# A change to a kernel

A Trainium2 kernel in Tile for eight cores. Each change is traced through the code before it is run; then its result is given, and at the end why.

## The inputs

From the reference program:

~~~python
D_MODEL = 1024
BATCH = 1
SEQ = 512
DEPTH = 1
CHUNK = 64
H_A = 8
D_A = 64
H_I = 4
D_I = 64
TOPK_MAX = 256
SPARSE_Q_BLOCK = 32
H_B = 4
D_B = 64
DENSE_Q_BLOCK = 128
D_FF = ((8 * D_MODEL + 3 * 256 - 1) // (3 * 256)) * 256
RMS_EPS = 1e-6
MASK_VALUE = -1e30
W_QA = H_A * D_A
W_KA = H_A * D_A
W_VA = H_A * D_A
W_QB = H_B * 2 * D_B
W_KB = H_B * 2 * D_B
W_VB = H_B * 2 * D_B
W_QI = H_I * D_I
W_KI = D_I
W_WI = H_I
W_G = 2 * D_MODEL
_WIDTHS = [W_QA, W_KA, W_VA, W_QB, W_KB, W_VB, W_QI, W_KI, W_WI, W_G]
SPLITS = [int(v) for v in np.cumsum(_WIDTHS)[:-1]]
W_IN = int(sum(_WIDTHS))
kernel_name = 'hybrid_dsa_diffattn_gated_block'
_drawn_inputs = setup_float32
def setup_float32(seed: int = 0) -> dict:
    key = jax.random.key(0)
    ks = jax.random.split(key, 24)
    f32 = jnp.float32
    def w(k, shape, fan_in, gain=1.0):
        return jax.random.normal(k, shape, f32) * (gain * fan_in ** -0.5)
    def g(k, n):
        return 1.0 + 0.02 * jax.random.normal(k, (DEPTH, n), f32)
    return {
        'x': jax.random.normal(ks[0], (BATCH, SEQ, D_MODEL), f32),
        'c': jax.random.normal(ks[1], (BATCH, D_MODEL), f32),
        'w_ada': w(ks[2], (DEPTH, D_MODEL, 6 * D_MODEL), D_MODEL, 0.5),
        'b_ada': 0.02 * jax.random.normal(ks[3], (DEPTH, 6 * D_MODEL), f32),
        'norm1_g': g(ks[4], D_MODEL),
        'w_in': w(ks[5], (DEPTH, D_MODEL, W_IN), D_MODEL),
        'qn_a': g(ks[6], D_A),
        'kn_a': g(ks[7], D_A),
        'qn_b': g(ks[8], D_B),
        'kn_b': g(ks[9], D_B),
        'lam_q1': 0.1 * jax.random.normal(ks[10], (DEPTH, D_B), f32),
        'lam_k1': 0.1 * jax.random.normal(ks[11], (DEPTH, D_B), f32),
        'lam_q2': 0.1 * jax.random.normal(ks[12], (DEPTH, D_B), f32),
        'lam_k2': 0.1 * jax.random.normal(ks[13], (DEPTH, D_B), f32),
        'subln_g': g(ks[14], 2 * D_B),
        'w_up_a': w(ks[15], (DEPTH, H_A * D_A, D_MODEL), H_A * D_A),
        'w_up_b': w(ks[16], (DEPTH, H_B * 2 * D_B, D_MODEL), H_B * 2 * D_B),
        'w_o': w(ks[17], (DEPTH, D_MODEL, D_MODEL), D_MODEL),
        'norm2_g': g(ks[18], D_MODEL),
        'w_ff1': w(ks[19], (DEPTH, D_MODEL, D_FF), D_MODEL),
        'w_ff3': w(ks[20], (DEPTH, D_MODEL, D_FF), D_MODEL),
        'w_ff2': w(ks[21], (DEPTH, D_FF, D_MODEL), D_FF),
    }
def setup_float32(seed=0):
    import zlib
    import numpy as np
    out = dict(_drawn_inputs(seed))
    spreads = {}
    factors = {'norm1_g': 4.969,
     'qn_a': 8.0,
     'kn_a': 8.0,
     'qn_b': 8.0,
     'kn_b': 8.0,
     'lam_q1': 200.0,
     'lam_k1': 2.677,
     'lam_q2': 47.8,
     'lam_k2': 8.863,
     'subln_g': 24.622,
     'norm2_g': 8.0}
    for name, (base, spread) in spreads.items():
        noise = np.random.default_rng([zlib.crc32(name.encode()), seed]).standard_normal(out[name].shape)
        drawn = base * np.exp(spread * noise) if base else spread * noise
        out[name] = __import__('jax').numpy.asarray(drawn.astype(out[name].dtype))
    for name, factor in factors.items():
        out[name] = (out[name] * factor).astype(out[name].dtype)
    return out
def setup_inputs():
    return {k: jnp.asarray(v).astype(jnp.bfloat16) for k, v in setup_float32(0).items()}
~~~

## The kernel

This version passes the check below.

~~~python
from contextlib import ExitStack
import numpy as np
import concourse.bass as bass
from concourse import mybir
from concourse.masks import make_identity
DT = mybir.dt
BF = DT.bfloat16
F32 = DT.float32
FR = DT.float32r
ALU = mybir.AluOpType
AF = mybir.ActivationFunctionType
AX = mybir.AxisListType
GROUPS = [list(range(8))]
PERM = (0, 2, 1, 3, 4, 6, 5, 7)
EIGHT = ("core_a", "core_b", "hbm")
def input_shard_spec():
    return {
        "w_ff1": (None, None, EIGHT),
        "w_ff3": (None, None, EIGHT),
        "w_ff2": (None, EIGHT, None),
    }
def kernel(tc, ins, outs):
    nc = tc.nc
    pid = nc.partition_id()
    V, A, G, T, S_ = nc.vector, nc.scalar, nc.gpsimd, nc.tensor, nc.sync
    p_idx = np.arange(128)[:, None]
    x_idx = np.arange(512)[None, :]
    own = np.arange(512)[:, None]
    dist_np = (-np.abs(own - x_idx) + np.where(x_idx // 64 <= own // 64, 0.0, -1e30)).astype(np.float32)
    strip_d = -np.abs(p_idx + 384 - x_idx).astype(np.float32)
    strip_m = np.where(x_idx // 64 <= 6 + p_idx // 64, 0.0, -1e30).astype(np.float32)
    strip_np = (strip_d + strip_m).astype(np.float32)
    adm_np = np.where(np.arange(512)[None, :] < 64 * (np.arange(8)[:, None] + 1), 0.0, -1e38).astype(np.float32)
    slope_np = (2.0 ** (-2.0 * (np.arange(8) // 2 + 1)))[:, None].astype(np.float32)
    slopea_np = np.stack([2.0 ** -(2.0 * np.arange(4) + 1 + (p // 64)) for p in range(128)]).astype(np.float32)
    strip_t = nc.inline_tensor(strip_np, name="strip_tab")
    adm_t = nc.inline_tensor(adm_np, name="adm_tab")
    slope_t = nc.inline_tensor(slope_np, name="slope_tab")
    slopea_t = nc.inline_tensor(slopea_np, name="slopea_tab")
    dist_t = nc.inline_tensor(dist_np, name="dist_tab")
    w_in = ins["w_in"][0].rearrange("(k p) n -> p k n", p=128)
    w_ada = ins["w_ada"][0].rearrange("(k p) n -> p k n", p=128)
    x_in = ins["x"][0]
    b_ada = ins["b_ada"][0]
    def after(inst, earlier):
        tc.add_manual_dep(
            inst.ins, earlier.ins.name,
            mybir.DependencyInfo(mybir.DependencyClass.Sync, mybir.DependencyReason.DATA),
            reason="load behind the exchange",
        )
    with ExitStack() as es:
        sb = es.enter_context(tc.sbuf_pool(name="sb", bufs=1))
        ps = es.enter_context(tc.psum_pool(name="ps", bufs=4))
        es.enter_context(tc.manual_schedule())
        def st(shape, dt, name, tag=None):
            return sb.tile(shape, dt, name=name, tag=tag or name)
        def bank(name="a", dt=F32, cols=512):
            return ps.tile([128, cols], dt, name=name, tag=name, bufs={"a": 3, "s": 4, "w": 1}[name])
        def coll(outs_, sems=1):
            return tc.collective(replica_groups=GROUPS, shared_outs=outs_, sems=sems)
        def colload(eng, name, src, n):
            t = st([128, n], BF, name)
            eng.dma_start(out=t[:], in_=src.rearrange("(k p) -> p k", p=128))
            return t
        xo = st([64, 1024], BF, "xo", "scw")
        S_.dma_start(out=xo[:], in_=x_in[bass.ds(pid * 64, 64), :])
        ccol = colload(A, "ccol", ins["c"][0], 8)
        bcol1 = colload(A, "bcol1", b_ada[bass.ds(pid * 256, 256)], 2)
        wada1 = st([128, 8, 256], BF, "wada1", "C2")
        S_.dma_start(out=wada1[:], in_=w_ada[:, :, bass.ds(pid * 256, 256)])
        A.preload_act_table_set("natural_log_exp_and_others")
        widx = st([128, 8, 324], BF, "widx", "W1")
        S_.dma_start(out=widx[:], in_=w_in[:, :, 3072:3396])
        g1col = colload(A, "g1col", ins["norm1_g"][0], 8)
        slopea = st([128, 5], F32, "slopea")
        A.dma_start(out=slopea[:, 0:4], in_=slopea_t[:, :])
        A.dma_start(out=slopea[:, 4:5], in_=slope_t[bass.ds(pid, 1), :].to_broadcast([128, 1]))
        wsrc = st([128, 512], BF, "wsrc")
        G.memset(wsrc[:], 0.0)
        def warm_pe(n, tag="w"):
            pw = bank(tag)
            for _ in range(n):
                T.matmul(pw[:], lhsT=wsrc[:, 0:128], rhs=wsrc[:], start=True, stop=True)
        def opened(tag, cols=512):
            pz = bank(tag)
            T.matmul(pz[:, 0:cols], lhsT=wsrc[:, 0:128], rhs=wsrc[:, 0:cols], start=True, stop=False)
            return pz
        def modmm(wt, nb, tag="a"):
            pm = bank(tag)
            for j in range(nb):
                for k in range(8):
                    T.matmul(pm[:, 2 * j:2 * j + 2], lhsT=wt(k)[:, 128 * j:128 * j + 128], rhs=cs2[:, k, :], start=(k == 0), stop=(k == 7))
            return pm
        def modsum(pm, nb, mloc, bcol):
            V.tensor_reduce(out=mloc[:, 0:nb], in_=pm[:, 0:2 * nb].rearrange("p (j t) -> p j t", t=2), op=ALU.add, axis=AX.X)
            return V.tensor_add(mloc[:, 0:nb], mloc[:, 0:nb], bcol[:])
        def hilo(rs, n, p, name):
            hi = st([p, n], BF, name + "hi")
            V.tensor_copy(hi[:], rs)
            hif = st([p, n], F32, name + "hif")
            V.tensor_copy(hif[:], hi[:])
            lo = st([p, n], F32, name + "lo")
            V.tensor_sub(lo[:], rs, hif[:])
            return hif, lo
        warm_pe(8)
        idb = st([128, 128], BF, "idb")
        make_identity(nc, idb[:])
        epsc = st([128, 1], F32, "epsc")
        V.memset(epsc[:], 1e-6)
        eps16 = st([128, 1], F32, "eps16")
        V.memset(eps16[:], 1e-6 * 2.0 ** -68)
        sat = st([128, 1], F32, "sat")
        V.memset(sat[:], 40.0)
        ones_f = st([128, 128], F32, "ones_f")
        V.memset(ones_f[:], 1.0)
        bd = [st([128, 128], F32, f"bd{j}") for j in range(2)]
        for j in range(2):
            V.memset(bd[j][:], 0.0)
        blk_f = st([128, 128], F32, "blk_f")
        V.memset(blk_f[:], 0.0)
        V.memset(blk_f[0:64, 0:64], 1.0)
        V.memset(blk_f[64:128, 64:128], 1.0)
        ss2f = st([128, 2], F32, "ss2f")
        V.memset(ss2f[:], 0.0)
        zer = st([64, 128], F32, "zer")
        V.memset(zer[:], 0.0)
        ii = st([128, 64], BF, "ii")
        V.tensor_add(ii[:], idb[:, 0:64], idb[:, 64:128])
        iif = st([128, 64], F32, "iif")
        V.tensor_copy(iif[:], ii[:])
        bb = st([128, 128], F32, "bb")
        for j in range(2):
            V.tensor_copy(bb[:, 64 * j:64 * j + 64], ii[:])
        dup = [st([128, 128], BF, f"dup{h}") for h in range(2)]
        for h in range(2):
            V.memset(dup[h][:], 0.0)
            V.tensor_copy(dup[h][64 * h:64 * h + 64, :], bb[64 * h:64 * h + 64, :])
        idr = st([128, 128], FR, "idr")
        V.tensor_copy(idr[:], idb[:])
        ones_r = st([128, 128], FR, "ones_r")
        V.tensor_copy(ones_r[:], ones_f[:])
        blk_r = st([128, 128], FR, "blk_r")
        V.tensor_copy(blk_r[:], blk_f[:])
        qz = st([64, 4, 2, 2, 64], FR, "qz")
        for u in range(2):
            G.tensor_copy(qz[:, :, u, 1 - u, :], zer[:].rearrange("p (a b) -> p a b", a=2)[:, 0:1, :].to_broadcast([64, 4, 64]))
        cen = st([128, 8], F32, "cen")
        V.tensor_scalar(out=cen[:], in0=ccol[:], scalar1=-1.0, scalar2=80.0, op0=ALU.mult, op1=ALU.min)
        A.activation(out=cen[:], in_=cen[:], func=AF.Exp)
        V.tensor_scalar(out=cen[:], in0=cen[:], scalar1=1.0, scalar2=None, op0=ALU.add)
        csf = st([128, 8], F32, "csf")
        V.reciprocal(out=csf[:], in_=cen[:])
        V.tensor_mul(csf[:], csf[:], ccol[:])
        cs2 = st([128, 8, 2], BF, "cs2")
        V.tensor_copy(cs2[:, :, 0], csf[:])
        V.tensor_sub(cs2[:, :, 1], csf[:], cs2[:, :, 0])
        sq_a = st([64, 1024], BF, "sq_a", "D2")
        sso = st([64, 1], F32, "sso")
        A.activation(out=sq_a[:], in_=xo[:], func=AF.Square, accum_out=sso[:])
        lno = st([64, 1], F32, "lno")
        A.activation(out=lno[:], in_=sso[:], func=AF.Ln, scale=1.0 / 1024, bias=epsc[0:64, :])
        rso = st([64, 1], F32, "rso")
        A.activation(out=rso[:], in_=lno[:], func=AF.Exp, scale=-0.5)
        mall1 = st([128, 8, 2], F32, "mall1")
        rall1 = st([64, 8, 1], F32, "rall1")
        mloc1 = st([128, 2], F32, "mloc1")
        warm_pe(3)
        with coll([mall1[:], rall1[:]], sems=2) as cc:
            incr = cc.remote_dma_broadcast_einops(rall1[:], rso[:], remote_sem=cc.sems[1], repeat="R p f -> S p R f")
            ohl = hilo(rso[:], 1, 64, "o")
            dgo = st([64, 2, 64], BF, "dgo")
            for u in range(2):
                V.tensor_scalar(out=dgo[:, u, :], in0=idb[0:64, 0:64], scalar1=ohl[u][:, 0:1], scalar2=None, op0=ALU.mult)
            pm1 = modmm(lambda k: wada1[:, k, :], 2)
            pxo = bank()
            for k in range(8):
                for u in range(2):
                    T.matmul(pxo[:, 64 * k:64 * k + 64], lhsT=xo[:, 128 * k:128 * k + 128], rhs=dgo[:, u, :], start=(u == 0), stop=(u == 1))
            pxt = bank("s", BF, 1024)
            for k in range(8):
                T.transpose(pxt[:, 64 * k:64 * k + 64], xo[:, 128 * PERM[k]:128 * PERM[k] + 128], idb[0:64, 0:64])
            gate0 = modsum(pm1, 2, mloc1, bcol1)
            inc = cc.remote_dma_broadcast_einops(mall1[:], mloc1[:], remote_sem=cc.sems[0], repeat="R p f -> S p R f")
            warm_pe(16)
            widxr = st([128, 8, 388], FR, "widxr", "B4")
            A.copy(out=widxr[:, 4:8, 0:320], in_=widx[:, 4:8, 0:320])
            xownT = st([128, 8, 64], BF, "xownT")
            A.copy(out=xownT[:].rearrange("p a b -> p (a b)"), in_=pxt[:, 0:512])
            cc.wait_inc(cc.sems[0], inc, acquire=[mall1[:]])
            G.tensor_copy(widxr[:, 0:4, 0:320], widx[:, 0:4, 0:320])
            G.tensor_copy(widxr[:, :, 320:384], widx[:, :, 256:320])
            G.tensor_copy(widxr[:, :, 384:388], widx[:, :, 320:324])
            cc.wait_inc(cc.sems[1], incr, acquire=[rall1[:]])
        xt = st([128, 4, 1024], BF, "xt", "B1")
        for t in range(4):
            d = S_.dma_start(out=xt[:, t, :], in_=x_in[128 * t:128 * t + 128, :])
            if t == 0:
                after(d, gate0)
        wqk = st([128, 8, 4, 64], BF, "wqk", "W2")
        for j, base in enumerate((0, 1536, 512, 2048)):
            S_.dma_start(out=wqk[:, :, j, :], in_=w_in[:, :, bass.ds(pid * 64 + base, 64)])
        gq = st([128, 2], BF, "gq")
        for i, (lo_, nm) in enumerate(((0, "qn_a"), (64, "qn_b"), (0, "kn_a"), (64, "kn_b"))):
            S_.dma_start(out=gq[lo_:lo_ + 64, i // 2:i // 2 + 1], in_=ins[nm][0].unsqueeze(1))
        admt = st([128, 256], F32, "admt")
        for h in range(2):
            S_.dma_start(out=admt[64 * h:64 * h + 64, :], in_=adm_t[bass.ds(pid, 1), 256 * h:256 * h + 256].to_broadcast([64, 256]))
        m1 = mall1[:].rearrange("p r j -> p (r j)")
        a1 = st([128, 8], F32, "a1")
        V.scalar_tensor_tensor(out=a1[:], in0=m1[:, 8:16], scalar=1.0, in1=g1col[:], op0=ALU.add, op1=ALU.mult)
        hl = st([128, 8, 2, 64], FR, "hl", "gt")
        hof = st([128, 8, 64], F32, "hof", "E0")
        pI = bank()
        for q in range(2):
            sl_ = slice(4 * q, 4 * q + 4)
            V.tensor_mul(hof[:, sl_, :], pxo[:, 256 * q:256 * q + 256].rearrange("p (k r) -> p k r", k=4), a1[:, sl_].unsqueeze(2).to_broadcast([128, 4, 64]))
            V.tensor_add(hof[:, sl_, :], hof[:, sl_, :], m1[:, sl_].unsqueeze(2).to_broadcast([128, 4, 64]))
            A.copy(out=hl[:, sl_, 0, :], in_=hof[:, sl_, :])
        for q in range(2):
            sl_ = slice(4 * q, 4 * q + 4)
            V.tensor_sub(hl[:, sl_, 1, :], hof[:, sl_, :], hl[:, sl_, 0, :])
        for k in range(8):
            T.matmul(pI[:, 0:388], lhsT=hl[:, k, :, :].rearrange("p a b -> p (a b)"), rhs=widxr[:, k, :], start=(k == 0), stop=(k == 7))
        rall = st([128, 4], F32, "rall")
        V.tensor_copy(rall[0:64, :], rall1[:, 0:8:2, 0])
        V.tensor_copy(rall[64:128, :], rall1[:, 1:8:2, 0])
        xhl = hilo(rall[:], 4, 128, "x")
        dgx = st([128, 4, 2, 128], BF, "dgx")
        for t in range(4):
            A.activation(out=dgx[:, t, 0, :], in_=idb[:], func=AF.Copy, scale=xhl[0][:, t:t + 1])
            V.tensor_scalar(out=dgx[:, t, 1, :], in0=idb[:], scalar1=xhl[1][:, t:t + 1], scalar2=None, op0=ALU.mult)
        dgs = []
        for j in range(5):
            d_ = st([128, 128], FR, f"dgs{j}")
            A.activation(out=d_[:], in_=idb[:], func=AF.Copy, scale=slopea[:, j:j + 1])
            dgs.append(d_)
        hr = st([128, 8, 512], FR, "hr", "B5")
        hbs = [st([128, 4, 512], BF, f"hb{q}", f"X{q}") for q in range(2)]
        hb = [hbs[k // 4][:, k % 4, :] for k in range(8)]
        pxs = {}
        def xmm(k):
            px = bank("s")
            for t in range(4):
                for u in range(2):
                    T.matmul(px[:, 128 * t:128 * t + 128], lhsT=xt[:, t, 128 * k:128 * k + 128], rhs=dgx[:, t, u, :], start=(u == 0), stop=(u == 1))
            pxs[k] = px
        def xev(k, act):
            if act:
                A.activation(out=hr[:, k, :], in_=pxs[k][:], func=AF.Identity, scale=a1[:, k:k + 1], bias=m1[:, k:k + 1])
            else:
                V.tensor_scalar(out=hr[:, k, :], in0=pxs[k][:], scalar1=a1[:, k:k + 1], scalar2=m1[:, k:k + 1], op0=ALU.mult, op1=ALU.add)
        wqkr = st([128, 8, 256], FR, "wqkr", "B7")
        kall = st([128, 8, 64], F32, "kall", "D3")
        with coll([kall[:]]) as cc:
            rowI = st([128, 388], F32, "rowI", "E1")
            V.tensor_copy(rowI[:, 256:388], pI[:, 256:388])
            A.copy(out=rowI[:, 0:256], in_=pI[:, 0:256])
            pK = bank()
            T.matmul(pK[:, 0:64], lhsT=rowI[:, 256:384], rhs=iif[:], start=True, stop=True)
            kio = st([128, 64], F32, "kio")
            gate1 = V.tensor_copy(kio[:], pK[:, 0:64])
            pT = bank()
            pT2 = bank("w")
            for j in range(2):
                T.matmul((pT, pT2)[j][:, 0:64], lhsT=rowI[:, 128 * j:128 * j + 128], rhs=iif[:], start=True, stop=True)
            T.matmul(pT[:, 192:196], lhsT=bb[:], rhs=rowI[:, 384:388], start=True, stop=True)
            inc = cc.remote_dma_broadcast_einops(kall[:], kio[:], remote_sem=cc.sems[0], repeat="R p f -> S p R f")
            for j in range(2):
                for h in range(2):
                    blk = slice(64 * h, 64 * h + 64)
                    if j == 0:
                        V.tensor_copy(bd[j][blk, blk], pT[blk, 0:64])
                    else:
                        A.copy(out=bd[j][blk, blk], in_=pT2[blk, 0:64])
            wcol = st([128, 2], F32, "wcol")
            V.tensor_copy(wcol[0:64, :], pT[0:64, 192:196:2])
            V.tensor_copy(wcol[64:128, :], pT[64:128, 193:196:2])
            swt = [st([128, 64], F32, f"swt{j}") for j in range(2)]
            for j in range(2):
                V.tensor_scalar(out=swt[j][:], in0=iif[:], scalar1=wcol[:, j:j + 1], scalar2=None, op0=ALU.mult)
            for k in range(2):
                xmm(k)
                xev(k, k % 2 == 0)
            cc.wait_inc(cc.sems[0], inc, acquire=[kall[:]])
        G.tensor_copy(wqkr[:], wqk[:].rearrange("p k a b -> p k (a b)"))
        wv = st([128, 8, 192], BF, "wv")
        d = S_.dma_start(out=wv[:, :, 0:64], in_=w_in[:, :, bass.ds(pid * 64 + 1024, 64)])
        after(d, gate1)
        S_.dma_start(out=wv[:, :, 64:192], in_=w_in[:, :, bass.ds((pid // 2) * 128 + 2560, 128)])
        strips = st([128, 512], F32, "strips", "ptb")
        S_.dma_start(out=strips[:], in_=strip_t[:, :])
        wg = st([128, 8, 2, 128], BF, "wg")
        for xx in range(2):
            for h in range(2):
                S_.dma_start(out=wg[:, 4 * h:4 * h + 4, xx, :], in_=w_in[:, 4 * h:4 * h + 4, bass.ds(pid * 128 + (3396 + 1024 * xx), 128)])
        dist = st([128, 512], F32, "dist", "D1")
        for h in range(2):
            S_.dma_start(out=dist[64 * h:64 * h + 64, :], in_=dist_t[bass.ds(pid * 64, 64), :])
        wada2 = [st([128, 4, 512], BF, f"wada2{h}", f"Y{h}") for h in range(2)]
        for h in range(2):
            for k in range(4):
                S_.dma_start(out=wada2[h][:, k, :], in_=w_ada[:, 4 * h + k, bass.ds(pid * 512 + 2048, 512)])
        bcol2 = colload(S_, "bcol2", b_ada[bass.ds(pid * 512 + 2048, 512)], 4)
        g2col = colload(S_, "g2col", ins["norm2_g"][0], 8)
        lamv = st([128, 4, 64], BF, "lamv")
        for j, nm in enumerate(("lam_q1", "lam_k1", "lam_q2", "lam_k2")):
            S_.dma_start(out=lamv[:, j, :], in_=ins[nm][0:1, :].to_broadcast([128, 64]))
        sgcol = st([128, 1], BF, "sgcol")
        S_.dma_start(out=sgcol[:], in_=ins["subln_g"][0].unsqueeze(1))
        rel = [st([128, 512], F32, f"rel{j}", f"rel{j}") for j in range(2)]
        for j in range(2):
            pl = bank()
            T.matmul(pl[:], lhsT=bd[j][:], rhs=kall[:].rearrange("p a b -> p (a b)"), start=True, stop=True)
            if j == 0:
                A.activation(out=rel[j][:], in_=pl[:], func=AF.Relu)
            else:
                V.tensor_scalar(out=rel[j][:], in0=pl[:], scalar1=0.0, scalar2=None, op0=ALU.max)
        psc = bank()
        for j in range(2):
            for h in range(2):
                T.matmul(psc[64 * h:64 * h + 64, 0:256], lhsT=swt[j][:], rhs=rel[j][:, 256 * h:256 * h + 256], start=(j == 0), stop=(j == 1))
        sc0 = st([128, 256], F32, "sc0")
        scw = st([128, 256], F32, "scw", "scw")
        V.tensor_add(sc0[:], psc[:, 0:256], admt[:])
        for k in range(2, 8):
            xmm(k)
            xev(k, True)
        for k in range(8):
            G.tensor_copy(hb[k], hr[:, k, :])
        m8 = st([128, 16, 8], F32, "m8")
        rounds = iter(range(16))
        def topk(n):
            for _ in range(n):
                r = next(rounds)
                src = sc0 if r == 0 else scw
                V.max(out=m8[:, r, :], in_=src[:])
                if r < 15:
                    V.match_replace(out=scw[:], in_to_replace=m8[:, r, :], in_values=src[:], imm_value=-3.4e38)
        gqf = st([128, 2], F32, "gqf")
        V.tensor_scalar(out=gqf[:, 0:1], in0=gq[:, 0:1], scalar1=0.125, scalar2=None, op0=ALU.mult)
        V.tensor_copy(gqf[:, 1:2], gq[:, 1:2])
        strip = st([128, 512], FR, "strip")
        G.tensor_copy(strip[:], strips[:])
        topk(10)
        qkn = [st([128, 512], FR, f"qkn{j}") for j in range(2)]
        pqs = {}
        rsq = [st([128, 512], F32, f"rsq{j}") for j in range(2)]
        sqq = [st([128, 512], FR, f"sqq{j}") for j in range(2)]
        for j in (1, 0):
            pqs[j] = bank()
            for k in range(8):
                T.matmul(pqs[j][:], lhsT=wqkr[:, k, 128 * j:128 * j + 128], rhs=hr[:, k, :], start=(k == 0), stop=(k == 7))
            A.activation(out=sqq[j][:], in_=pqs[j][:], func=AF.Square)
        def qknorm(j):
            pms = bank("w")
            T.matmul(pms[:], lhsT=blk_r[:], rhs=sqq[j][:], start=True, stop=True)
            A.activation(out=rsq[j][:], in_=pms[:], func=AF.Ln, scale=1.0 / 64, bias=epsc[:])
            A.activation(out=rsq[j][:], in_=rsq[j][:], func=AF.Exp, scale=-0.5)
            return V.scalar_tensor_tensor(out=qkn[j][:], in0=pqs[j][:], scalar=gqf[:, j:j + 1], in1=rsq[j][:], op0=ALU.mult, op1=ALU.mult)
        sg = st([128, 8, 2, 64], BF, "sg")
        pgs = {}
        gths = {}
        def gatemm(xx):
            pgs[xx] = bank()
            for k in range(8):
                T.matmul(pgs[xx][:], lhsT=wg[:, k, xx, :], rhs=hb[k], start=(k == 0), stop=(k == 7))
        def gateact(xx):
            th = st([128, 512], F32, f"th{xx}", f"E{xx}")
            A.activation(out=th[:], in_=pgs[xx][:], func=AF.Exp, scale=-1.0)
            G.tensor_scalar(out=th[:], in0=th[:], scalar1=2.0 ** 57, scalar2=None, op0=ALU.min)
            gths[xx] = th
        def gateact2(xx):
            th = gths[xx]
            A.activation(out=th[:], in_=th[:], func=AF.Ln, bias=1.0)
            A.activation(out=sg[:, :, xx, :], in_=th[:].rearrange("p (a b) -> p a b", a=8), func=AF.Exp, scale=-1.0)
        vt = st([128, 4, 192], BF, "vt")
        def vproj(t):
            pv = bank()
            for k in range(8):
                T.matmul(pv[:, 0:192], lhsT=hb[k][:, 128 * t:128 * t + 128], rhs=wv[:, k, :], start=(k == 0), stop=(k == 7))
            A.copy(out=vt[:, t, :], in_=pv[:, 0:192])
        qknorm(1)
        vproj(0)
        gate2 = qknorm(0)
        for t in range(1, 4):
            vproj(t)
        wupb = [st([128, 2, 1024], BF, f"wupb{q}", f"Z{q}") for q in range(2)]
        wupa = st([128, 4, 1024], BF, "wupa", "B4")
        wo = st([128, 8, 1024], BF, "wo", "B5")
        for w, nm, nk in (((lambda k: wupb[k // 2][:, k % 2, :]), "w_up_b", 4), ((lambda k: wupa[:, k, :]), "w_up_a", 4), ((lambda k: wo[:, k, :]), "w_o", 8)):
            for k in range(nk):
                for h in range(2):
                    d = S_.dma_start(out=w(k)[:, 512 * h:512 * h + 512], in_=ins[nm][0, 128 * k:128 * k + 128, 512 * h:512 * h + 512])
                    if nm == "w_up_b" and k == 0 and h == 0:
                        after(d, gate2)
        wf1 = st([128, 8, 352], BF, "wf1", "W1")
        wf3 = st([128, 8, 352], BF, "wf3")
        for q in ((0, 4), (2, 6)):
            for k in q:
                for w, nm in ((wf1, "w_ff1"), (wf3, "w_ff3")):
                    S_.dma_start(out=w[:, k:k + 2, :], in_=ins[nm][0, 128 * k:128 * k + 256, :].rearrange("(k p) n -> p k n", p=128))
        wf2 = st([128, 3, 1024], BF, "wf2", "W2")
        for h in range(2):
            for b in range(3):
                m = 128 if b < 2 else 96
                S_.dma_start(out=wf2[0:m, b, 512 * h:512 * h + 512], in_=ins["w_ff2"][0, 128 * b:128 * b + m, 512 * h:512 * h + 512])
        qrc = st([64, 8, 64], FR, "qrc")
        kra = st([64, 8, 512], FR, "kra", "B1")
        vall = st([128, 4, 8, 64], BF, "vall")
        rcvb = st([128, 8, 64], BF, "rcvb")
        m2t = st([128, 8, 4], F32, "m2t")
        grc = st([128, 8, 128], BF, "grc")
        with coll([qrc[:], kra[:], vall[:], rcvb[:], m2t[:], grc[:]], sems=5) as cc:
            incq = cc.remote_dma_broadcast_einops(qrc[:], qkn[0][0:64, :].rearrange("p (s f) -> p s f", s=8), remote_sem=cc.sems[0], rearrange="R p S f -> S p R f")
            incq += cc.remote_dma_broadcast_einops(kra[:], qkn[1][0:64, :], remote_sem=cc.sems[0], repeat="R p f -> S p R f")
            negm = st([128, 4], F32, "negm")
            sums = st([128, 4], F32, "sums")
            rs = st([128, 4], F32, "rs")
            pes = []
            pSs = {}
            def bscore(i):
                n = 128 * (i + 1)
                pSs[i] = bank("s")
                T.matmul(pSs[i][:, 0:n], lhsT=qkn[0][64:128, 128 * i:128 * i + 128], rhs=qkn[1][64:128, 0:n], start=True, stop=False)
                T.matmul(pSs[i][:, 0:n], lhsT=dgs[4][:], rhs=strip[:, 384 - 128 * i:512], start=False, stop=True)
            def bmax(i):
                n = 128 * (i + 1)
                V.tensor_reduce(out=negm[:, i:i + 1], in_=pSs[i][:, 0:n], op=ALU.max, axis=AX.X, negate=True)
                pe = st([128, n], BF, f"p{i}")
                A.activation(out=pe[:], in_=pSs[i][:, 0:n], func=AF.Exp, bias=negm[:, i:i + 1], accum_out=sums[:, i:i + 1])
                pes.append(pe)
            for i in range(4):
                bscore(i)
            incv = cc.remote_dma_broadcast_einops(vall[:], vt[:, :, 0:64], remote_sem=cc.sems[4], repeat="R p t f -> S p t R f")
            gatemm(0)
            lpr = st([128, 2, 64], F32, "lpr")
            lsum = st([128, 2], F32, "lsum")
            G.tensor_mul(lpr[:], lamv[:, 0:4:2, :], lamv[:, 1:4:2, :])
            distr = st([128, 512], FR, "distr", "sqq0")
            G.tensor_copy(distr[:], dist[:])
            topk(1)
            for i in range(4):
                bmax(i)
            cc.wait_inc(cc.sems[0], incq, acquire=[qrc[:], kra[:]])
            for u in range(2):
                G.tensor_copy(qz[:, :, u, u, :], qrc[:, u:8:2, :])
            gateact(0)
            V.tensor_reduce(out=lsum[:], in_=lpr[:], op=ALU.add, axis=AX.X)
            topk(2)
            V.reciprocal(out=rs[:], in_=sums[:])
            topk(3)
            warm_pe(4)
            pts = [bank("s") for _ in range(4)]
            for i in range(4):
                dg = st([128, 128], BF, f"dg{i}")
                A.activation(out=dg[:], in_=idb[:], func=AF.Copy, scale=rs[:, i:i + 1])
                for jj in range(i + 1):
                    T.matmul(pts[jj][:, 128 * i:128 * i + 128], lhsT=pes[i][:, 128 * jj:128 * jj + 128], rhs=dg[:], start=True, stop=True)
            lex = st([128, 2], F32, "lex")
            A.activation(out=lex[:], in_=lsum[:], func=AF.Exp)
            ptb = st([128, 4, 512], BF, "ptb", "ptb")
            for jj in range(4):
                A.copy(out=ptb[:, jj, 128 * jj:512], in_=pts[jj][:, 128 * jj:512])
            gatemm(1)
            gateact(1)
            gateact2(0)
            po = bank()
            for jj in range(4):
                T.matmul(po[:, 128 * jj:512], lhsT=vt[:, jj, 64:192], rhs=ptb[:, jj, 128 * jj:512], start=(jj == 0), stop=(jj == 3))
            snd = st([128, 8, 64], BF, "snd")
            A.copy(out=snd[:].rearrange("p a b -> p (a b)"), in_=po[:])
            gateact2(1)
            incb = cc.remote_dma_broadcast_einops(rcvb[:], snd[:], remote_sem=cc.sems[1], rearrange="R p S f -> S p R f")
            cc.wait_inc(cc.sems[4], incv, acquire=[vall[:]])
            psA = [bank("s") for _ in range(4)]
            for j in range(4):
                for u in range(2):
                    T.matmul(psA[j][:], lhsT=qz[:, j, u, :, :].rearrange("p a b -> p (a b)"), rhs=kra[:, 2 * j + u, :], start=(u == 0), stop=False)
                T.matmul(psA[j][:], lhsT=dgs[j][:], rhs=distr[:], start=False, stop=False)
            mv = m8[:].rearrange("p a b -> p (a b)")
            sw = st([128, 128], F32, "sw")
            V.tensor_copy(sw[0:64, :], mv[64:128, :])
            V.tensor_copy(sw[64:128, :], mv[0:64, :])
            uns = st([128, 128], F32, "uns")
            V.tensor_tensor(out=uns[64:128, :], in0=mv[64:128, :], in1=sw[64:128, ::-1], op=ALU.is_le)
            V.tensor_tensor(out=uns[0:64, :], in0=mv[0:64, :], in1=sw[0:64, ::-1], op=ALU.is_lt)
            V.scalar_tensor_tensor(out=uns[:], in0=uns[:], scalar=2.5e38, in1=mv, op0=ALU.mult, op1=ALU.add)
            thr = st([128, 1], F32, "thr")
            V.tensor_reduce(out=thr[:], in_=uns[:], op=ALU.min, axis=AX.X)
            eq = st([128, 256], F32, "eq")
            V.tensor_scalar(out=eq[:], in0=sc0[:], scalar1=thr[:, 0:1], scalar2=None, op0=ALU.is_equal)
            nt = st([128, 1], F32, "nt")
            V.tensor_scalar(out=sw[:], in0=uns[:], scalar1=thr[:, 0:1], scalar2=0.0, op0=ALU.is_equal, op1=ALU.add, accum_out=nt[:])
            cum = st([128, 256], F32, "cum")
            V.tensor_tensor_scan(out=cum[:], data0=eq[:], data1=eq[:], initial=0.0, op0=ALU.add, op1=ALU.max)
            V.scalar_tensor_tensor(out=cum[:], in0=cum[:], scalar=nt[:, 0:1], in1=eq[:], op0=ALU.is_le, op1=ALU.mult)
            V.scalar_tensor_tensor(out=cum[:], in0=sc0[:], scalar=thr[:, 0:1], in1=cum[:], op0=ALU.is_gt, op1=ALU.add)
            msk = st([128, 256], BF, "msk")
            V.tensor_scalar(out=msk[:], in0=cum[:], scalar1=-1.0, scalar2=1e30, op0=ALU.add, op1=ALU.mult)
            negA = st([128, 4], F32, "negA")
            sumA = st([128, 4], F32, "sumA")
            rsA = st([128, 4], F32, "rsA")
            for j in range(4):
                for h in range(2):
                    T.matmul(psA[j][:, 256 * h:256 * h + 256], lhsT=dup[h][:], rhs=msk[:], start=False, stop=(h == 1))
            peA, ptA = [], []
            def amax(j):
                V.tensor_reduce(out=negA[:, j:j + 1], in_=psA[j][:], op=ALU.max, axis=AX.X, negate=True)
            def aexp(j):
                pe = st([128, 512], BF, f"pa{j}", f"p{j}")
                A.activation(out=pe[:], in_=psA[j][:], func=AF.Exp, bias=negA[:, j:j + 1], accum_out=sumA[:, j:j + 1])
                peA.append(pe)
            def atr(j):
                V.reciprocal(out=rsA[:, j:j + 1], in_=sumA[:, j:j + 1])
                dg = st([128, 128], BF, f"dga{j}", f"dg{j}")
                V.tensor_scalar(out=dg[:], in0=idb[:], scalar1=rsA[:, j:j + 1], scalar2=None, op0=ALU.mult)
                ptp = bank("s")
                for jj in range(4):
                    T.matmul(ptp[:, 128 * jj:128 * jj + 128], lhsT=peA[j][:, 128 * jj:128 * jj + 128], rhs=dg[:], start=True, stop=True)
                pta = st([128, 4, 128], BF, f"pta{j}")
                ptA.append((ptp, pta))
            def aev(j, act):
                ptp, pta = ptA[j]
                if act:
                    A.copy(out=pta[:].rearrange("p a b -> p (a b)"), in_=ptp[:])
                else:
                    V.tensor_copy(pta[:].rearrange("p a b -> p (a b)"), ptp[:])
                for jj in range(4):
                    T.matmul(poA[j // 2][:, 128 * (j % 2):128 * (j % 2) + 128], lhsT=vall[:, jj, 2 * j:2 * j + 2, :].rearrange("p a b -> p (a b)"), rhs=pta[:, jj, :], start=(jj == 0), stop=(jj == 3))
            pm2 = modmm(lambda k: wada2[k // 4][:, k % 4, :], 4, "w")
            for j in range(4):
                amax(j)
                aexp(j)
            incg = cc.remote_dma_broadcast_einops(grc[:], sg[:].rearrange("p c a b -> p c (a b)"), remote_sem=cc.sems[3], rearrange="R p S f -> S p R f")
            cc.wait_inc(cc.sems[1], incb, acquire=[rcvb[:]])
            ob = st([128, 4, 64], F32, "ob")
            obf = ob[:].rearrange("p a b -> p (a b)")
            nlam = st([128, 1], F32, "nlam")
            V.tensor_sub(nlam[:], lex[:, 1:2], lex[:, 0:1])
            V.tensor_scalar(out=nlam[:], in0=nlam[:], scalar1=-(0.8 - 0.6), scalar2=None, op0=ALU.add)
            V.scalar_tensor_tensor(out=ob[:], in0=rcvb[:, 1:8:2, :], scalar=nlam[:, 0:1], in1=rcvb[:, 0:8:2, :], op0=ALU.mult, op1=ALU.add)
            oab = st([128, 256], F32, "oab")
            V.tensor_scalar(out=oab[:], in0=obf, scalar1=2.0 ** 65, scalar2=-(2.0 ** 65), op0=ALU.min, op1=ALU.max)
            osq = st([128, 256], FR, "osq")
            A.activation(out=osq[:], in_=oab[:], func=AF.Square, scale=2.0 ** -34)
            for j in range(4):
                atr(j)
            sgf = st([128, 1], F32, "sgf")
            V.tensor_scalar(out=sgf[:], in0=sgcol[:], scalar1=0.8 * 2.0 ** -34, scalar2=None, op0=ALU.mult)
            pss = bank()
            T.matmul(pss[:, 0:256], lhsT=ones_r[:], rhs=osq[:], start=True, stop=True)
            poA = [bank(), bank()]
            aev(0, False)
            aev(1, True)
            rkp = st([128, 256], F32, "rkp")
            A.activation(out=rkp[:], in_=pss[:, 0:256], func=AF.Ln, scale=1.0 / 128, bias=eps16[:])
            A.activation(out=rkp[:], in_=rkp[:], func=AF.Exp, scale=-0.5)
            aev(2, False)
            aev(3, True)
            V.scalar_tensor_tensor(out=rkp[:], in0=pss[:, 0:256], scalar=2.0 ** 60, in1=rkp[:], op0=ALU.is_lt, op1=ALU.mult)
            yb = st([128, 4, 64], BF, "yb")
            V.scalar_tensor_tensor(out=yb[:].rearrange("p a b -> p (a b)"), in0=obf, scalar=sgf[:, 0:1], in1=rkp[:], op0=ALU.mult, op1=ALU.mult)
            mloc2 = st([128, 4], F32, "mloc2")
            modsum(pm2, 4, mloc2, bcol2)
            incm = cc.remote_dma_broadcast_einops(m2t[:], mloc2[:], remote_sem=cc.sems[2], repeat="R p f -> S p R f")
            cc.wait_inc(cc.sems[2], incm, acquire=[m2t[:]])
            cc.wait_inc(cc.sems[3], incg, acquire=[grc[:]])
        m2 = m2t[:].rearrange("p r j -> p (r j)")
        a2 = st([128, 8], F32, "a2")
        G.tensor_scalar(out=a2[:], in0=m2[:, 16:24], scalar1=1.0, scalar2=None, op0=ALU.add)
        G.tensor_mul(a2[:], a2[:], g2col[:])
        def up(w, y, pu):
            for k, c in [(k, c) for k in range(2) for c in range(8)] + [(k, c) for c in range(8) for k in (2, 3)]:
                if True:
                    T.matmul(pu[:, 64 * c:64 * c + 64], lhsT=w(k)[:, 128 * c:128 * c + 128], rhs=y[:, k, :], start=False, stop=(k == 3 and c == 7))
        pub = opened("a")
        pua = opened("s")
        pout = [opened("s", 256), opened("s", 256)]
        up(lambda k: wupb[k // 2][:, k % 2, :], yb, pub)
        mgb = st([128, 8, 64], F32, "mgb")
        yap = st([128, 4, 64], BF, "yap")
        for u in range(2):
            pov = poA[u][:, 0:256].rearrange("p (j w r) -> p j w r", j=2, w=2)
            for w in range(2):
                dst = yap[64 * w:64 * w + 64, 2 * u:2 * u + 2, :]
                if u == 0:
                    A.copy(out=dst, in_=pov[64 * w:64 * w + 64, :, w, :])
                else:
                    V.tensor_copy(dst, pov[64 * w:64 * w + 64, :, w, :])
        V.tensor_mul(mgb[:], pub[:].rearrange("p (a b) -> p a b", a=8), grc[:, :, 64:128])
        up(lambda k: wupa[:, k, :], yap, pua)
        mga = st([128, 8, 64], F32, "mga")
        mg = st([128, 8, 64], BF, "mg")
        for q in range(2):
            sl_ = slice(4 * q, 4 * q + 4)
            V.tensor_mul(mga[:, sl_, :], pua[:, 256 * q:256 * q + 256].rearrange("p (a b) -> p a b", a=4), grc[:, sl_, 0:64])
            V.tensor_add(mg[:, sl_, :], mga[:, sl_, :], mgb[:, sl_, :])
            for ps_ in range(8):
                for k in range(4 * q, 4 * q + 4):
                    T.matmul(pout[ps_ // 4][:, 64 * (ps_ % 4):64 * (ps_ % 4) + 64], lhsT=wo[:, k, 128 * PERM[ps_]:128 * PERM[ps_] + 128], rhs=mg[:, k, :], start=False, stop=(k == 7 and ps_ % 4 == 3))
        x2 = st([128, 8, 64], FR, "x2")
        sqx2 = st([128, 8, 64], FR, "sqx2", "D2")
        pss2 = bank()
        for q in range(2):
            for ps_ in range(4 * q, 4 * q + 4):
                V.scalar_tensor_tensor(out=x2[:, ps_, :], in0=pout[q][:, 64 * (ps_ % 4):64 * (ps_ % 4) + 64], scalar=m2[:, PERM[ps_]:PERM[ps_] + 1], in1=xownT[:, ps_, :], op0=ALU.mult, op1=ALU.add)
            A.activation(out=sqx2[:, 4 * q:4 * q + 4, :], in_=x2[:, 4 * q:4 * q + 4, :], func=AF.Square)
            for ps_ in range(4 * q, 4 * q + 4):
                T.matmul(pss2[:, 0:64], lhsT=ones_r[:], rhs=sqx2[:, ps_, :], start=(ps_ == 0), stop=(ps_ == 7))
        rs2 = st([128, 64], F32, "rs2")
        A.activation(out=rs2[:], in_=pss2[:, 0:64], func=AF.Ln, scale=1.0 / 1024, bias=epsc[:])
        A.activation(out=rs2[:], in_=rs2[:], func=AF.Exp, scale=-0.5)
        h2f = st([128, 8, 64], F32, "h2f")
        h2s = st([128, 8, 64], BF, "h2s")
        h2a = [st([128, 2, 8, 128], BF, f"h2a{q}", f"X{q}") for q in range(2)]
        with coll([h2a[0][:], h2a[1][:]], sems=4) as cc:
            incs = []
            for q in range(4):
                for ps_ in (2 * q, 2 * q + 1):
                    i = PERM[ps_]
                    V.scalar_tensor_tensor(out=h2f[:, ps_, :], in0=x2[:, ps_, :], scalar=a2[:, i:i + 1], in1=rs2[:], op0=ALU.mult, op1=ALU.mult)
                for ps_ in (2 * q, 2 * q + 1):
                    i = PERM[ps_]
                    if q % 2 == 0:
                        V.tensor_scalar(out=h2s[:, ps_, :], in0=h2f[:, ps_, :], scalar1=m2[:, 8 + i:9 + i], scalar2=None, op0=ALU.add)
                    else:
                        A.activation(out=h2s[:, ps_, :], in_=h2f[:, ps_, :], func=AF.Identity, bias=m2[:, 8 + i:9 + i])
                incs.append(cc.remote_dma_broadcast_einops(h2a[q // 2][:, q % 2], h2s[:, 2 * q:2 * q + 2, :].rearrange("p a r -> p (a r)"), remote_sem=cc.sems[q], repeat="R p f -> S p R f"))
            warm = st([128, 1], F32, "warm")
            A.activation(out=warm[:], in_=rs2[:, 0:1], func=AF.Silu)
            warm_pe(12)
            for q in range(4):
                cc.wait_inc(cc.sems[q], incs[q], acquire=[h2a[q // 2][:, q % 2]])
        gt = st([128, 3, 512], BF, "gt", "gt")
        pfs1 = [(bank("s"), bank("s")), (bank("s"), bank("s")), (bank(), bank())]
        for q in range(4):
            for b in range(3):
                m = 128 if b < 2 else 96
                for w, pf in zip((wf1, wf3), pfs1[b]):
                    for ps_ in (2 * q, 2 * q + 1):
                        T.matmul(pf[0:m, :], lhsT=w[:, PERM[ps_], 128 * b:128 * b + m], rhs=h2a[q // 2][:, q % 2, :, 64 * (ps_ % 2):64 * (ps_ % 2) + 64], start=(ps_ == 0), stop=(ps_ == 7))
        for b in range(3):
            m = 128 if b < 2 else 96
            sl = st([128, 512], F32, f"sl{b}", f"E{b % 2}")
            A.activation(out=sl[0:m, :], in_=pfs1[b][0][0:m, :], func=AF.Silu)
            V.tensor_mul(gt[0:m, b, :], sl[0:m, :], pfs1[b][1][0:m, :])
        fsnd = [st([128, 8, 256], BF, "fsnd0", "Y0"), st([128, 2, 8, 128], BF, "fsnd1", "Y1")]
        frcv = [st([128, 8, 256], BF, "frcv0", "X0"), st([128, 2, 8, 128], BF, "frcv1", "X1")]
        yall = [st([128, 8, 256], BF, f"yall{q}", f"Z{q}") for q in range(2)]
        yob = st([128, 4, 128], BF, "yob")
        out_v = outs[0][0].rearrange("(R r) (q h f) -> q h r R f", r=64, h=2, q=2)
        with coll([frcv[0][:], frcv[1][:], yall[0][:], yall[1][:]], sems=6) as cc:
            inca, incy = [], []
            pieces = [(fsnd[0][:], frcv[0][:], 0, 4), (fsnd[1][:, 0], frcv[1][:, 0], 4, 6), (fsnd[1][:, 1], frcv[1][:, 1], 6, 8)]
            def ff2(ps_, pf, bs):
                for b in bs:
                    m = 128 if b < 2 else 96
                    T.matmul(pf[:], lhsT=wf2[0:m, b, 128 * PERM[ps_]:128 * PERM[ps_] + 128], rhs=gt[0:m, b, :], start=(b == 0), stop=(b == 2))
            pf0 = [bank("s") for _ in range(4)]
            for bs in ((0,), (1,)):
                for ps_ in range(4):
                    ff2(ps_, pf0[ps_], bs)
            for i, (snd_, rcv_, lo, hi) in enumerate(pieces):
                for ps_ in range(lo, hi):
                    c = PERM[ps_]
                    if ps_ < 4:
                        pf = pf0[ps_]
                        ff2(ps_, pf, (2,))
                    else:
                        pf = bank()
                        ff2(ps_, pf, range(3))
                    dst = snd_[:, :, 64 * (ps_ - lo):64 * (ps_ - lo) + 64]
                    srcv = pf[:].rearrange("p (a b) -> p a b", a=8)
                    if ps_ % 2 == 0:
                        V.tensor_scalar(out=dst, in0=srcv, scalar1=m2[:, 24 + c:25 + c], scalar2=None, op0=ALU.mult)
                    else:
                        A.activation(out=dst, in_=srcv, func=AF.Copy, scale=m2[:, 24 + c:25 + c])
                inca.append(cc.remote_dma_broadcast_einops(rcv_, snd_, remote_sem=cc.sems[i], rearrange="R p S f -> S p R f"))
            psy = [opened("s", 256 if i == 0 else 128) for i in range(3)]
            for i, (snd_, rcv_, lo, hi) in enumerate(pieces):
                for j in range((hi - lo) // 2):
                    T.matmul(psy[i][:, 128 * j:128 * j + 128], lhsT=x2[:, lo + 2 * j:lo + 2 * j + 2, :].rearrange("p a b -> p (a b)"), rhs=idr[:], start=False, stop=False)
            for i, (snd_, rcv_, lo, hi) in enumerate(pieces):
                n = 64 * (hi - lo)
                warm_pe(4)
                cc.wait_inc(cc.sems[i], inca[i], acquire=[rcv_])
                for j in range((hi - lo) // 2):
                    for r in range(8):
                        T.matmul(psy[i][:, 128 * j:128 * j + 128], lhsT=rcv_[:, r, 128 * j:128 * j + 128], rhs=idb[:], start=False, stop=(r == 7 and 2 * j + 2 == hi - lo))
                dst = yob[:, lo // 2:hi // 2, :].rearrange("p a b -> p (a b)")
                if i != 1:
                    A.copy(out=dst, in_=psy[i][:, 0:n])
                else:
                    V.tensor_copy(dst, psy[i][:, 0:n])
                ydst = yall[0][:] if i == 0 else yall[1][:, :, 128 * (i - 1):128 * i]
                incy.append(cc.remote_dma_broadcast_einops(ydst, dst, remote_sem=cc.sems[3 + i], repeat="R p f -> S p R f"))
            for q in range(2):
                for i in ((0,), (1, 2))[q]:
                    ydst = yall[0][:] if i == 0 else yall[1][:, :, 128 * (i - 1):128 * i]
                    cc.wait_inc(cc.sems[3 + i], incy[i], acquire=[ydst])
                for h in range(2):
                    eng = S_ if h == 0 else A
                    eng.dma_start(out=out_v[q, h], in_=yall[q][64 * h:64 * h + 64, :, :])
~~~

## The check

Each version is built for the chip and then run in the instruction-level simulator with its race detector on. The run must end, and the outputs must be finite and agree with the reference within bounds. A version can fail by a data race, a semaphore race, a deadlock, NaN or inf, wrong values, a read of memory that it has not written, or a refusal by the build. The simulator fills memory that was never written with NaN and refuses most reads of bytes that still belong to an earlier tile. Tile gives a tile its slot at its first write; tiles of one tag take their slots in the order in which the code first writes them, while other ready work may be reordered; a deadlock over slots is found when the kernel is built.

## Change 1, to the kernel above

~~~diff
--- before.py
+++ after.py
@@ -449,7 +449,7 @@
             topk(2)
             V.reciprocal(out=rs[:], in_=sums[:])
             topk(3)
-            warm_pe(4)
+            gatemm(1)
             pts = [bank("s") for _ in range(4)]
             for i in range(4):
                 dg = st([128, 128], BF, f"dg{i}")
@@ -461,15 +461,19 @@
             ptb = st([128, 4, 512], BF, "ptb", "ptb")
             for jj in range(4):
                 A.copy(out=ptb[:, jj, 128 * jj:512], in_=pts[jj][:, 128 * jj:512])
-            gatemm(1)
-            gateact(1)
-            gateact2(0)
             po = bank()
             for jj in range(4):
                 T.matmul(po[:, 128 * jj:512], lhsT=vt[:, jj, 64:192], rhs=ptb[:, jj, 128 * jj:512], start=(jj == 0), stop=(jj == 3))
             snd = st([128, 8, 64], BF, "snd")
             A.copy(out=snd[:].rearrange("p a b -> p (a b)"), in_=po[:])
+            gateact(1)
+            gateact2(0)
             gateact2(1)
+            sgf = st([128, 1], F32, "sgf")
+            G.tensor_scalar(out=sgf[:], in0=sgcol[:], scalar1=0.8 * 2.0 ** -34, scalar2=None, op0=ALU.mult)
+            nlam = st([128, 1], F32, "nlam")
+            G.tensor_sub(nlam[:], lex[:, 1:2], lex[:, 0:1])
+            G.tensor_scalar(out=nlam[:], in0=nlam[:], scalar1=-(0.8 - 0.6), scalar2=None, op0=ALU.add)
             incb = cc.remote_dma_broadcast_einops(rcvb[:], snd[:], remote_sem=cc.sems[1], rearrange="R p S f -> S p R f")
             cc.wait_inc(cc.sems[4], incv, acquire=[vall[:]])
             psA = [bank("s") for _ in range(4)]
@@ -528,25 +532,21 @@
                 for jj in range(4):
                     T.matmul(poA[j // 2][:, 128 * (j % 2):128 * (j % 2) + 128], lhsT=vall[:, jj, 2 * j:2 * j + 2, :].rearrange("p a b -> p (a b)"), rhs=pta[:, jj, :], start=(jj == 0), stop=(jj == 3))
             pm2 = modmm(lambda k: wada2[k // 4][:, k % 4, :], 4, "w")
-            for j in range(4):
-                amax(j)
-                aexp(j)
-            incg = cc.remote_dma_broadcast_einops(grc[:], sg[:].rearrange("p c a b -> p c (a b)"), remote_sem=cc.sems[3], rearrange="R p S f -> S p R f")
             cc.wait_inc(cc.sems[1], incb, acquire=[rcvb[:]])
             ob = st([128, 4, 64], F32, "ob")
             obf = ob[:].rearrange("p a b -> p (a b)")
-            nlam = st([128, 1], F32, "nlam")
-            V.tensor_sub(nlam[:], lex[:, 1:2], lex[:, 0:1])
-            V.tensor_scalar(out=nlam[:], in0=nlam[:], scalar1=-(0.8 - 0.6), scalar2=None, op0=ALU.add)
             V.scalar_tensor_tensor(out=ob[:], in0=rcvb[:, 1:8:2, :], scalar=nlam[:, 0:1], in1=rcvb[:, 0:8:2, :], op0=ALU.mult, op1=ALU.add)
             oab = st([128, 256], F32, "oab")
             V.tensor_scalar(out=oab[:], in0=obf, scalar1=2.0 ** 65, scalar2=-(2.0 ** 65), op0=ALU.min, op1=ALU.max)
             osq = st([128, 256], FR, "osq")
             A.activation(out=osq[:], in_=oab[:], func=AF.Square, scale=2.0 ** -34)
+            warm_pe(8)
+            for j in range(4):
+                amax(j)
+                aexp(j)
+            incg = cc.remote_dma_broadcast_einops(grc[:], sg[:].rearrange("p c a b -> p c (a b)"), remote_sem=cc.sems[3], rearrange="R p S f -> S p R f")
             for j in range(4):
                 atr(j)
-            sgf = st([128, 1], F32, "sgf")
-            V.tensor_scalar(out=sgf[:], in0=sgcol[:], scalar1=0.8 * 2.0 ** -34, scalar2=None, op0=ALU.mult)
             pss = bank()
             T.matmul(pss[:, 0:256], lhsT=ones_r[:], rhs=osq[:], start=True, stop=True)
             poA = [bank(), bank()]
~~~

### Trace

1. Hunks in order.
 - Hunk 1: `warm_pe(4)` (tag "w") gives way to `gatemm(1)` (tag "a", `wg`, `hb`), ahead of the four `pts` banks.
 - Hunk 2: `gatemm(1)` leaves its old place; `gateact(1)` and `gateact2(0)` move behind the `snd` copy; `sgf` and `nlam` are now computed on GpSimd, before `incb`.
 - Hunk 3: the `sems[1]` wait, `ob`, `oab` and `osq` come before the `amax`/`aexp` loop; `warm_pe(8)` (tag "w") is added after `osq`; `incg` follows the loop; the old `nlam` and `sgf` lines go.

2. Hunk 1, tag "a", three slots. First writes run `pqs[1]`, `pqs[0]`, the four `pv`, `pgs[0]`, `pgs[1]`, `po`, `pss`, `poA[0]`, `poA[1]`. The order is the same as before. `pgs[1]` needs the slot of `pv` 1, which was emptied by `A.copy(out=vt[:, t, :]...)`, well earlier in the code. `po` needs `pv` 3, also emptied. `pss` needs `pgs[0]`, read by the Exp in `gateact(0)`; `poA[0]` and `poA[1]` need the slots of `po` and `pgs[1]`, read by the `snd` copy and in `gateact(1)`, both still ahead of them. Tag "a" has no inversion.

3. Does `gatemm(1)` read anything late? `wg` was loaded and `hb` converted long before, and `gatemm(0)` already used both. The loss of the `warm_pe(4)` tile frees a turn of "w" and removes no data.

4. Hunk 2, the activations. `th1` uses tag "E1", whose earlier tile `rowI` was last read in the index exchange. `gateact2(1)` still follows `gateact(1)`, so `gths[1]` exists. `sg` is complete before the `incg` send, which comes after both.

5. Hunk 2, the GpSimd lines. `sgf`, `sgcol`, `nlam` and `lex` are all in SBUF, so the skill's ban on GpSimd touching PSUM is not met. `sgcol` is loaded by DMA; `lex` is written by `A.activation(out=lex[:], in_=lsum[:], func=AF.Exp)` above. `nlam` is read next by the `ob` line, `sgf` by `yb`; both writers come first. The second `nlam` operation reads what the first wrote on the same partitions, a dependency that Tile tracks.

6. Hunk 3, the exchange. Can the earlier wait on `sems[1]` block the peers? Each core sends `incb` before reaching it, and nothing that this send waits for needs `rcvb`, so no cross-core cycle appears. `incg` is sent after the wait, yet nothing needed for `rcvb` depends on it. The number of increments and waits per semaphore is unchanged.

7. Hunk 3, tag "s": `psA` fills four slots. Each `ptp` in `atr(j)` needs `psA[j]` released by `aexp(j)`, and the loop of `amax`/`aexp` still stands before the `atr` loop. That closes for j = 0 through 3.

8. Hunk 3, tag "w", bufs 1. `pm2 = modmm(lambda k: ..., 4, "w")` writes the only "w" bank with 32 pairs-wide matmuls. The next tile of the tag used to be the `warm_pe(12)` bank in the `h2a` exchange, after `modsum(pm2, 4, mloc2, bcol2)`. Now `warm_pe(8)` calls `pw = bank("w")` between them. Is there a read of `pm2` before it that would release the slot? None: the sole reader is `modsum`, near the end of the block, after `yb`. So the first matmul into `pw` waits for `modsum`'s `V.tensor_reduce`.

9. Can VectorE reach that reduce? The kernel is under `tc.manual_schedule()`, so the code's order is taken per engine. Before `modsum`, VectorE has `aev(0, False)`, i.e. `V.tensor_copy(pta..., ptp[:])`. That waits for the `ptp` matmuls of `atr(0)`, which stand on TensorE behind the eight `pw` matmuls. The Trainium skill's TensorE page says MATMULs start and complete in program order, so they cannot overtake. The cycle is: `pw` matmul waits for `modsum`; `modsum` stands behind the `pta` copy; that copy waits for `ptp`; `ptp` stands behind `pw`. A second arm runs through `pss`: its matmul is also behind `pw`, and `yb`, before `modsum`, needs `rkp` from `pss`.

10. Could reordering open it? `modsum` itself depends only on `pm2` and `bcol2`, so a scheduler that hoisted it over the earlier VectorE work would break the cycle. The code asks for manual scheduling, and every other reuse of "w" (`pT2`, the two `pms`) has its reader ahead of the next tile, so nothing printed relies on hoisting. The internals of the manual mode are not printed.

11. Weighing. The slot moves in "a" and "s", the GpSimd operands and the semaphore counts all close. The "w" slot cycle is present in code order on every core and is met before any value could be wrong; a clobbered `pm2` cannot come first, since the slot is withheld until its reader is done. The forecast is a deadlock over the single "w" bank, most likely found at build.

Verdict before the run: it deadlocks (chance of passing: 5 in 100).

### Result

The version deadlocked.

~~~text
concourse.bass_interp.DeadlockException: Deadlock detected!
Tile w_903 (needed by I-904, InstMatmult from kernel.py::83) is waiting for a slot of tag 'w' (without tag= or offset=, a tile's tag is its name) of pool 'ps' (bufs=1); all of that tag's slots are held by w_863.
If the tiles on a line above must be live at the same time, raise bufs= for their tag or give some of them another tag.
Core 0, ins I-905, InstMatmult from kernel.py::83 deadlocked waiting for instruction I-904, InstMatmult from kernel.py::83 to start in instruction I-905
Core 0, ins I-906, InstMatmult from kernel.py::83 deadlocked waiting for instruction I-905, InstMatmult from kernel.py::83 to start in instruction I-906
Core 0, ins I-929, InstMatmult from kernel.py::523 deadlocked waiting for instruction I-911, InstMatmult from kernel.py::83 to start in instruction I-929
Core 0, ins I-930, InstMatmult from kernel.py::523 deadlocked waiting for instruction I-929, InstMatmult from kernel.py::523 to start in instruction I-930
Core 0, ins I-931, InstMatmult from kernel.py::523 deadlocked waiting for instruction I-930, InstMatmult from kernel.py:
~~~

## Trying a fix

Steps 8 and 9 found it: `w_903` is the bank of `warm_pe(8)`, whose matmuls I-904 to I-911 come from line 83; `w_863` is `pm2`. Line 523, the `ptp` matmul I-929, waits behind I-911. The warm-up must draw its "w" bank before `pm2` does.

~~~diff
--- before.py
+++ after.py
@@ -532,4 +532,5 @@
                 for jj in range(4):
                     T.matmul(poA[j // 2][:, 128 * (j % 2):128 * (j % 2) + 128], lhsT=vall[:, jj, 2 * j:2 * j + 2, :].rearrange("p a b -> p (a b)"), rhs=pta[:, jj, :], start=(jj == 0), stop=(jj == 3))
+            warm_pe(8)
             pm2 = modmm(lambda k: wada2[k // 4][:, k % 4, :], 4, "w")
             cc.wait_inc(cc.sems[1], incb, acquire=[rcvb[:]])
@@ -541,5 +542,4 @@
             osq = st([128, 256], FR, "osq")
             A.activation(out=osq[:], in_=oab[:], func=AF.Square, scale=2.0 ** -34)
-            warm_pe(8)
             for j in range(4):
                 amax(j)
~~~

The eight matmuls read only `wsrc`, and their bank now follows the `pms` of `qknorm(0)`, long since read by its Ln. `pm2` then waits only for matmuls ahead of it on TensorE, and the next "w" tile, in `warm_pe(12)`, follows `modsum`. No count, space total or value changes. The remaining risk is a fault of the reordered exchange or GpSimd lines that the deadlock hid; their slots and dependencies close in the code, so that risk weighs little. Chance of passing: 93 in 100.

The patched version passed the check.

The run confirms that the patched version completes, with outputs within bounds and no second fault that the check can see in the moved exchange, activations or GpSimd lines; it was not run on a chip. The sentence that the warm-up must draw its "w" bank before `pm2` is too strict: a warm-up placed behind `modsum` would close no cycle over that bank either. The patch cures the fault, since the cycle is gone. It adds no wait on another engine, and gives up only the warm-up's place directly before the `ptp` matmuls: `pm2` now stands between. No other printed "w" bank shows the slip.

## Why change 1 failed

A tile of a one-slot tag can be written only after the last reader of the tile before it, so that reader must not stand behind the new tile's work. This follows from `"w": 1`, the placement of `modsum` and the message's slot line; the Trainium skill's TensorE page adds that MATMULs keep program order. The starting kernel was protected by having no "w" tile between `pm2` and `modsum`.

On a chip. The build stops while the instructions are being ordered, so no program exists and nothing reaches a chip.

The trace in hindsight. Steps 8 and 9 decided it, and both hold: the single "w" slot, then the route by which VectorE reaches `modsum`.

Step 2 is false where it says "`pgs[1]` needs the slot of `pv` 1". In its own list, three tiles back from `pgs[1]` is `pv` 2; `pv` 1 is three back from `pgs[0]`. Its conclusion stands, because `pv` 2 is also emptied by its `A.copy` earlier in the code.

Step 10 left open whether a scheduler might hoist `modsum`; the deadlock shows that no hoisting opened the cycle. The patched version passed, so steps 2 to 7 missed no fault that the check can see.

To carry over. When a filler such as `warm_pe` is moved or added, find the tile whose slot it will take and check that the last use of that tile does not wait, directly or through other engines, for the filler or for work queued behind it.
